# Gated linear attention and pooling block followed by sixteen routed experts

A Trainium2 kernel in Tile, and a series of changes to it. Each change is traced through the code, then its result is given.

The kernel mixes 16 tiles of 128 tokens by gated linear attention and causal pooling, adds the result to the residual in `out_proj`, and routes each token to experts. `split` cuts operands into float32r high and low parts on ScalarE and VectorE, and TensorE forms the products in eight PSUM banks handed out by `bank`, two for `mm` and one for each other tag. In the expert loop, rows of `hn_dram` are gathered by indirect DMA, transposed and passed through `gate_up` or `gate_rows` and then `down`; each part, but for the last expert's, is scatter-added into `oe`, and `oe` rows of earlier experts are gathered back onto `RT[e]`. `square`, `finish` and `scale_out` then normalise `RT[e]` in place and store it to `out`. Tracked tile accesses order most of this, `must_follow` adds waits, `queued_after` adds queue order, and `add_oe` and `store` remove tracked ties with `tc.declare_no_dep`.

## The inputs

The reference program's inputs, by name, type and shape:

~~~text
x: float32 [1, 2048, 1024]
meta_tokens: float32 [16, 1024]
norm_mix_w: float32 [1, 1024]
w_in: float32 [1, 1024, 2064]
w_gate_up: float32 [1, 16, 256]
b_gate: float32 [1, 256]
gla_norm_w: float32 [1, 128]
pool_w: float32 [1, 4, 128, 128]
pool_scale: float32 [1, 512]
w_out: float32 [1, 1024, 1024]
norm_ffn_w: float32 [1, 1024]
w_router_group: float32 [1, 1024, 4]
b_router_group: float32 [1, 4]
w_router_expert: float32 [1, 1024, 16]
b_router_expert: float32 [1, 16]
w_expert_gate: float32 [1, 16, 1024, 256]
w_expert_up: float32 [1, 16, 1024, 256]
w_expert_down: float32 [1, 16, 256, 1024]
final_norm_w: float32 [1024]
~~~

## The kernel

This version passes the check below. Parts that the changes do not touch are left out, as marked.

~~~python
import numpy as np
from contextlib import ExitStack
import concourse.bass as bass
import concourse.bacc as _bacc
import concourse.tile as _tile
from concourse import mybir
F32 = mybir.dt.float32
F32R = mybir.dt.float32r
BF = mybir.dt.bfloat16
I32 = mybir.dt.int32
AF = mybir.ActivationFunctionType
OP = mybir.AluOpType
AX = mybir.AxisListType
PSUM = bass.MemoryType.PSUM
DRAM = bass.MemoryType.DRAM
NT = 16
D = 1024
KB = 8
NMETA = 16
NE = 16
EPS = 1e-6
SCALE = 2.0 ** 26
CAP = 320
MEDIUM = 288
SMALL = 256
MID = 5
LARGE = 10
EARLY = 13
FIRST = 2
OOB = 4096.0
GB, RB = 6, 6
WRB = 5
def newton_rstd(nc, pool, name, ms, n, p=128, out=None):
    y = pool.tile([128, n], F32, name=f"{name}_y")[:p]
    t = pool.tile([128, n], F32, name=f"{name}_t")[:p]
    r = pool.tile([128, n], F32, name=f"{name}_r")[:p] if out is None else out
# ... lines 37 to 46 left out
def seed_rstd(nc, pool, ms, n, p=128):
    V = nc.vector
    y = pool.tile([128, n], F32, name="sr_y", bufs=3)[:p]
    t = pool.tile([128, n], F32, name="sr_t", bufs=3)[:p]
# ... lines 51 to 61 left out
def body(ctx, tc, I, O):
    nc = tc.nc
    V = nc.vector
    out = O["out"]
    per = ctx.enter_context(tc.tile_pool(name="per", bufs=1))
    dram = ctx.enter_context(tc.tile_pool(name="dram", bufs=1, space=DRAM))
    psum = ctx.enter_context(tc.tile_pool(name="psum", bufs=1, space=PSUM))
    raw = ctx.enter_context(tc.tile_pool(name="raw", bufs=3))
    c1 = ctx.enter_context(ExitStack())
    st = c1.enter_context(tc.tile_pool(name="st", bufs=1))
    we = c1.enter_context(tc.tile_pool(name="we", bufs=2))
    sl = c1.enter_context(tc.tile_pool(name="sl", bufs=1))
    wk = c1.enter_context(tc.tile_pool(name="wk", bufs=2))
    def bank(tag, shape=(128, 512)):
        return psum.tile(list(shape), F32, name=tag, bufs=2 if tag == "mm" else 1)
    def must_follow(ins, earlier):
        for o_ in earlier:
            tc.add_manual_dep(ins.ins, o_.ins.name,
                              mybir.DependencyInfo(mybir.DependencyClass.Sync, mybir.DependencyReason.DATA),
                              reason="rows written through indices")
    def queued_after(ins, earlier):
        tc.add_manual_dep(ins.ins, earlier.ins.name,
                          mybir.DependencyInfo(mybir.DependencyClass.NoSync, mybir.DependencyReason.DATA),
                          reason="order in the queue")
    def load_raw(src):
        r = raw.tile([128, 1024], F32, name="raw")
        nc.sync.dma_start(r, src)
        return r
    def split_scaled(hi, lo, src, s):
        return (nc.scalar.activation(hi, src, AF.Copy, scale=s),
                V.scalar_tensor_tensor(lo, src, s, hi.bitcast(F32), op0=OP.mult, op1=OP.subtract))
    def split(hi, lo, src, eng=None):
        return (nc.scalar.activation(hi, src, AF.Copy),
                (eng or V).tensor_tensor(lo, src, hi.bitcast(F32), op=OP.subtract))
    WP = [[per.tile([128, 1024], F32R, name=f"ws{k}{h}") for h in range(2)] for k in range(KB // 2)]
    WS = [[WP[k // 2][h][:, (k % 2) * 512:(k % 2) * 512 + 512] for h in range(2)] for k in range(KB)]
    WB = [[per.tile([128, 1060], F32R, name=f"wb{k}{h}") for h in range(2)] for k in range(KB)]
    nc.scalar.preload_act_table_set("natural_log_exp_and_others")
    X, R = {}, {}
    def load_x(t):
        xt = we.tile([128, KB, 128], F32, name="xt", bufs=1)
        nc.sync.dma_start(xt, I["xT"][t - 1])
        return xt
    def split_x(t, xt):
        c = slice(16 + 128 * ((t + 1) % 2), 144 + 128 * ((t + 1) % 2))
        X[t] = XH[:, :, c], XL[:, :, c]
        split(*X[t], xt)
    XM = st.tile([128, KB, 48], F32R, name="XM")
    XH = st.tile([128, KB, 272], F32R, name="XH")
    XL = st.tile([128, KB, 272], F32R, name="XL")
    vecs = per.tile([128, 3, KB], F32, name="vecs")
    nc.scalar.dma_start(vecs, I["vecs"])
    nm, nf, gn = vecs[:, 0, :], vecs[:, 1, :], vecs[:, 2, 0:1]
    ident = per.tile([128, 128], F32, name="ident")
# ... lines 116 to 118 left out
    caus_f = st.tile([128, 128], F32, name="caus_f")
# ... lines 120 to 123 left out
    def iota(name, n, step, base=0, pm=0, pool=per):
        a = pool.tile([128, n], F32, name=name)
        nc.gpsimd.iota(a, pattern=[[step, n]], base=base, channel_multiplier=pm, allow_small_or_imprecise_dtypes=True)
        return a
    iota16 = iota("iota16", 16, 1)
    FIXED = 2
    def by_expert(name, fixed, rest):
        a = sl.tile([128, 16], F32, name=name)
        nc.gpsimd.memset(a[:, :FIXED], fixed)
        nc.gpsimd.memset(a[:, FIXED:], rest)
        return a
# ... lines 135 to 141 left out
    counts = sl.tile([128, 16], F32, name="counts")
    place = per.tile([128, 16], F32, name="place")
    expert_at = per.tile([128, 16], I32, name="expert_at")
    desc4 = iota("desc4", 4, -1, base=4, pool=sl)
    tok_all = iota("tok_all", NT, 128, pm=1)
    ones_b = per.tile([128, 128], BF, name="ones_b")
    V.memset(ones_b, 1.0)
    before_b = per.tile([128, 128], BF, name="before_b")
    V.tensor_tensor(before_b, caus_f, ident, op=OP.subtract)
    sv_all = per.tile([128, NT, 8], F32, name="sv_all")
    nc.gpsimd.memset(sv_all, 0.0)
    tab = per.tile([128, 48, 8], I32, name="tab")
# ... lines 154 to 159 left out
    table = dram.tile([48 * 128, 8], I32, name="table")
    table_fill = nc.gpsimd.dma_start(table.rearrange("(p n) w -> p n w", n=48), tab)
    hn_dram = dram.tile([NT * 128, D], F32, name="hn_dram")
    oe = dram.tile([NT * 128, D], F32, name="oe")
    tab2 = dram.tile([128, 8], I32, name="tab2")
    y_dram = dram.tile([NT, 128, 512], F32, name="y_dram")
    reset = st.tile([128, 4, 64], F32, name="reset")
    V.memset(reset, 1.0)
    V.memset(reset[:, :, 0:1], 0.0)
    rstd_all = st.tile([128, NT + 1], F32, name="rstd_all")
    nrstd_all = st.tile([128, NT + 1], F32, name="nrstd_all")
    rl_all = sl.tile([128, NT, 20], F32, name="rl_all")
    r0 = st.tile([128, KB, 20], F32, name="r0")
    wgu = st.tile([17, 256], F32, name="wgu")
    bias_r = sl.tile([128, 20], F32, name="bias_r")
    wr = st.tile([128, KB, 20], F32, name="wr")
    wr2 = st.tile([128, KB, 52], F32R, name="wr2")
    pw = st.tile([128, 4, 128], F32, name="pw")
    scratch = [st.tile([128, 1536], F32, name="scr0"), st.tile([128, 1280], F32, name="scr1")]
# ... lines 179 to 182 left out
    UT = [a[:, 0:1088].rearrange("p (g t) -> p g t", g=4) for a in scratch]
    sc = st.tile([128, 4, 128], F32, name="sc")
    GA = [st.tile([17, 128], F32, name=f"ga{i}") for i in range(2)]
    S = [st.tile([128, 2, 128], F32, name=f"S{i}") for i in range(2)]
    acc = [sl.tile([128, 16], BF, name=f"acc{i}") for i in range(2)]
    rec = [sl.tile([128, 2, 8], I32, name=f"rec{i}") for i in range(3)]
# ... lines 189 to 196 left out
    def late_constants():
        nc.gpsimd.dma_start(wgu, I["wgu"])
        nc.gpsimd.dma_start(bias_r, I["rbias"].partition_broadcast(128))
        nc.gpsimd.dma_start(wr, I["wr"])
        nc.gpsimd.dma_start(pw, I["pw"])
        V.tensor_tensor(wr, wr, vecs[:, 1, :, None].to_broadcast([128, KB, 20]), op=OP.mult)
        V.tensor_tensor(pw, pw, vecs[:, 2, 1:5, None].to_broadcast([128, 4, 128]), op=OP.mult)
        V.tensor_copy(wr2[:, :, 20:32], iota16[:, None, 0:1].to_broadcast([128, KB, 12]))
        queued_after(split(wr2[:, :, 0:20], wr2[:, :, 32:52], wr)[0], marks[2])
    oe_ops, table_ops, out_ops = [], [], []
    marks = {}
    def load_rstd(t, load_after=(), square_after=None):
        n = 128 if t else NMETA
        xn = wk.tile([128, D], F32, name="xn")
        must_follow(nc.sync.dma_start(xn[:n], I["xn"][t - 1] if t else I["mn"]), load_after)
        sq = wk.tile([128, D], BF, name="sq", bufs=1)
        ss = wk.tile([128, 1], F32, name="ss")
# ... lines 214 to 216 left out
        ms = wk.tile([128, 1], F32, name="ms")
# ... lines 218 to 220 left out
    GROUPS = ((0, 0, 512), (1, 0, 512), (1, 512, 786), (1, 786, 1060))
    GROUPS_META = ((0, 0, 256), (1, 0, 264), (1, 264, 528))
    def proj_evac(t, i, p, after=None):
        def meta(dst, src):
            o_ = nc.scalar.activation(dst[:m], src[:m], AF.Copy, scale=rs)
            if after:
                must_follow(o_, after)
            V.scalar_tensor_tensor(dst[:m], src[32:48], rs, dst[:m], op0=OP.mult, op1=OP.add)
        m = 128 if t else NMETA
        rs = rstd_all[:m, t:t + 1]
        if i == 0:
            if t:
                kq = we.tile([128, 512], F32, name="kq")
                marks[t] = nc.scalar.activation(kq, p, AF.Copy, scale=rs)
                v = we.tile([128, 512], F32, name="v")
            else:
                kq = we.tile([128, 512], F32, name="kq0", tag="o2", bufs=1)
                meta(kq[:, :256], p[:, :256])
                v = wk.tile([128, 512], F32, name="v0", tag="y")
            g = we.tile([128, 16], F32, name="g") if t else kq[:, 256:272]
            G = e = None
            if t:
                G = wk.tile([128, 512], F32, name="G")
                e = we.tile([128, 512], F32, name="e", bufs=1)
# ... lines 245 to 281 left out
    def proj(t):
        for i, g in enumerate(GROUPS):
            p = bank(("mm", "mm", "m2", "mm")[i])
            for k in range(KB):
                proj_k(t, k, g, p)
            proj_evac(t, i, p)
# ... lines 288 to 305 left out
    def gla(t):
# ... lines 307 to 312 left out
        for b in range(2 if meta else 4):
            nc.tensor.transpose(tp[:, b, :n], kq[:n, b * 128:(b + 1) * 128], ident[:n, :n])
        zg = bank("zg")
        nc.tensor.transpose(zg[0:16, 256:256 + n], g[:n], ident[:n, :n])
        V.tensor_copy(ga[0:16, :n], zg[0:16, 256:256 + n])
# ... lines 318 to 321 left out
        def wt(i):
            return scratch[0][:, i * 256:i * 256 + 256].rearrange("p (f t) -> p f t", f=2)[:, :, :n]
        la = wt(0)
        nc.scalar.activation(la, z, AF.Abs)
        nc.scalar.activation(la, la, AF.Exp, scale=-1.0)
        nc.scalar.activation(la, la, AF.Ln, bias=1.0)
        l2 = wt(1)
# ... lines 329 to 336 left out
        E1, E2, ke = wt(3), wt(4), wt(5)
        nc.scalar.activation(E1, b_, AF.Exp, scale=1.0 / 16.0)
        nc.scalar.activation(E2, b_, AF.Exp, scale=-1.0 / 16.0)
        if meta:
            V.tensor_mul(ke, tp[:, 0:2, :n], E2)
            V.tensor_tensor(ke, ke, E1[:, :, n - 1:n].to_broadcast([128, 2, n]), op=OP.mult)
        else:
# ... lines 344 to 353 left out
            V.tensor_tensor(ke, kx[:, :, 0:2, :].rearrange("p f c t -> p f (c t)"),
                            E1[:, :, 127:128].to_broadcast([128, 2, 128]), op=OP.mult)
        tk = bank("tp", (128, 2, 128))
        for f in range(2):
            nc.tensor.transpose(tk[:n, f, :], ke[:, f, :], ident)
        keT = we.tile([128, 2, 128], F32, name="keT", bufs=1)
        nc.scalar.activation(keT[:n], tk[:n], AF.Copy)
        if not meta:
            sp = bank("sp", (128, 4, 128))
            for f in range(2):
                kf = kx[:, f, :, :].rearrange("p c t -> p (c t)")
                nc.tensor.matmul(sp[:, 2 * f:2 * f + 2, 64:128], kf[:, 0:128], qz[:, f, :, 0, :], start=True, stop=True)
                nc.tensor.matmul(sp[:, 2 * f:2 * f + 2, 0:64], kf[:, 128:256], qz[:, f, :, 1, :], start=True, stop=True)
            V.copy_predicated(sc, caus[:, None, :].to_broadcast([128, 4, 128]), sp)
            o = bank("o", (128, 4, 128))
            for h in range(4):
                f, hh = divmod(h, 2)
# ... lines 371 to 373 left out
        if t < NT:
            ds = bank("ds", (128, 2, 256))
            for f in range(2):
                nc.tensor.matmul(ds[:, f, :], keT[:n, f, :], v[:n, f * 256:(f + 1) * 256], start=True, stop=True)
            if not meta:
                d2 = we.tile([128, 2], F32, name="d2")
                V.tensor_tensor(d2, E1[:, :, 63], E1[:, :, 127], op=OP.mult)
            for f in range(2):
                for h in range(2):
                    hp = slice(64 * h, 64 * h + 64)
                    dsh = ds[hp, f, h * 128:(h + 1) * 128]
                    if meta:
                        V.tensor_copy(Sn[hp, f, :], dsh)
# ... lines 387 to 390 left out
        o2 = we.tile([128, 4, 128], F32, name="o2", bufs=1)
        nc.scalar.activation(o2, o, AF.Square)
        so = we.tile([128, 4], F32, name="so")
        V.tensor_reduce(so, o2, axis=AX.X, op=OP.add)
        mo = we.tile([128, 4], F32, name="mo")
        V.tensor_scalar(mo, so, 1.0 / 128, EPS, op0=OP.mult, op1=OP.add)
        ro = newton_rstd(nc, we, "ro", mo, 4)
        y = wk.tile([128, 4, 128], F32, name="y")
# ... lines 399 to 402 left out
    def r0_part(jb):
        ps = bank("m2", (128, 256))
        for c in range(4):
            if c % 2 == 0:
                r = load_raw(I["woT"][jb, c // 2])
            h = wk.tile([128, 512], F32R, name="yh")
            l = wk.tile([128, 512], F32R, name="yL")
            queued_after(split(h, l, r[:, c % 2 * 512:c % 2 * 512 + 512])[0], marks[jb + 4])
            for d in range(2):
                k, cs = 2 * c + d, slice(d * 256, d * 256 + 256)
# ... lines 413 to 415 left out
        rt = we.tile([128, 256], F32, name="r0t", bufs=1)
        V.tensor_copy(rt[:52], ps[:52])
        pt = bank("m2", (128, 2, 52))
        for a in range(2):
            nc.tensor.transpose(pt[:, a, :], rt[:52, a * 128:(a + 1) * 128], ident[:52, :52])
# ... lines 421 to 423 left out
    def pool_weights():
        for k in range(KB):
            if k % 2 == 0:
                r = load_raw(I["wpool"][k // 2])
            split_scaled(WS[k][0], WS[k][1], r[:, k % 2 * 512:k % 2 * 512 + 512], nm[:, k:k + 1])
    def out_weights(ks):
        for k in ks:
            r = load_raw(I["wout"][k])
            if k >= 4:
                for c0, c1_, src in ((0, 512, r[:, :512]), (512, 1024, r[:, 512:]), (1024, 1044, r0[:, k, :])):
                    split_scaled(WB[k][0][:, c0:c1_], WB[k][1][:, c0:c1_], src, gn)
                continue
            for a, (c0, c1_) in enumerate(((0, 512), (512, 778), (778, 1044))):
                p = bank(("sp", "o", "ds")[a])
                nc.tensor.matmul(p[:, :min(c1_, 1024) - c0], pw[:, k, :], r[:, c0:min(c1_, 1024)], start=True, stop=True)
                if a == 2:
                    nc.tensor.matmul(p[:, 246:266], pw[:, k, :], r0[:, k, :], start=True, stop=True)
                split(WB[k][0][:, c0:c1_], WB[k][1][:, c0:c1_], p[:, :c1_ - c0])
    def load_pair(p):
        for t in (2 * p + 1, 2 * p + 2):
            split_x(t, load_x(t))
        rows = bank("tp")
        for t, c, n in ((0, 0, NMETA), (2 * p + 1, 16, 128), (2 * p + 2, 144, 128)):
            if t or not p:
                nc.tensor.transpose(rows[:, c:c + n], rstd_all[:n, t:t + 1].to_broadcast([n, 128]), ident[:n, :n])
        rb = we.tile([128, 272], F32, name="rb", bufs=1)
        c = 16 if p else 0
        nc.scalar.activation(rb[:, c:], rows[:, c:272], AF.Copy)
        X["rb"] = rb
    def load_rows(t):
        xn = wk.tile([128, D], F32, name="xn")
        nc.sync.dma_start(xn, I["xn"][t - 1])
        yl = we.tile([128, 512], F32, name="v")
        nc.sync.dma_start(yl, y_dram[t - 1])
        X[t] = xn, yl
    def pool_pair(p, between=None):
# ... lines 460 to 464 left out
        for b0 in range(0, 4, w):
            if between:
                between(b0)
            ps = bank("mm")[:, :w * n].rearrange("p (b t) -> p b t", b=w)
            for b in range(w):
                c = slice((b0 + b) * 128, (b0 + b) * 128 + 128)
# ... lines 471 to 475 left out
    def mix_y(t):
        yl = X[t][1]
        ty = bank("zg", (128, 4, 128))
        for b in range(4):
            nc.tensor.transpose(ty[:, b, :], yl[:, b * 128:(b + 1) * 128], ident)
        yh = wk.tile([128, 4, 128], F32R, name="yh")
        yL = wk.tile([128, 4, 128], F32R, name="yL")
        split(yh, yL, ty)
        X[t] = X[t] + (yh, yL)
    def pool_mix(t):
        if len(X[t]) == 2:
            mix_y(t)
        o = 128 * ((t + 1) % 2)
        ut = UT[(t - 1) // 2 % 2][:, :, o:o + 144]
        s2 = we.tile([128, 4, 144], F32, name="s2", tag="kq")
        V.tensor_add(s2[:, :, 2:144], ut[:, :, 2:144], ut[:, :, 1:143])
        s4 = we.tile([128, 3, 144], F32, name="s4", tag="e", bufs=1)
        V.tensor_add(s4[:, :, 4:144], s2[:, 1:4, 4:144], s2[:, 1:4, 2:142])
        s8 = we.tile([128, 2, 144], F32, name="s8", tag="keT", bufs=1)
        V.tensor_add(s8[:, :, 8:144], s4[:, 1:3, 8:144], s4[:, 1:3, 4:140])
        s16 = we.tile([128, 128], F32, name="s16", bufs=1)
        V.tensor_add(s16, s8[:, 1, 16:144], s8[:, 1, 8:136])
        pd = we.tile([128, 4, 128], F32, name="pd", tag="o2", bufs=1)
        for gi, sw in enumerate((s2[:, 0, 16:144], s4[:, 0, 16:144], s8[:, 0, 16:144], s16)):
            V.scalar_tensor_tensor(pd[:, gi, :], sw, 0.5 ** (gi + 1), ut[:, gi, 16:144], op0=OP.mult, op1=OP.subtract)
        ph = wk.tile([128, 4, 128], F32R, name="ph", tag="G")
        pl = wk.tile([128, 4, 128], F32R, name="pl", tag="y")
        split(ph, pl, pd)
        X[t] = X[t] + (ph, pl)
    OUT, added, picked = {}, [None] * 3, [None]
    def out_proj(t, a):
        xn, _, yh, yL, ph, pl = X[t]
        if a == 0:
            OUT[t] = (wk.tile([128, 20], F32, name="lg"), wk.tile([128, 3], F32, name="s3"),
                      wk.tile([128, D], BF, name="sq", bufs=1))
        lg, s3, sq = OUT[t]
        c = slice(a * 348, a * 348 + 348)
        p = bank(("sp", "o", "ds")[a])
        for k in (4, 5, 6, 7, 0, 1, 2, 3):
            h, l = (ph[:, k, :], pl[:, k, :]) if k < 4 else (yh[:, k - 4, :], yL[:, k - 4, :])
# ... lines 516 to 519 left out
        xs = xn[:, a * 348:a * 348 + n]
        added[a] = V.tensor_add(xs, p[:, :n], xs)
        nc.scalar.activation(sq[:, a * 348:a * 348 + n], xs, AF.Square, accum_out=s3[:, a:a + 1])
        if a == 2:
            V.tensor_add(lg, p[:, 328:348], rl_all[:, t - 1, :])
    def route_pick(t):
        T = lambda n, w, dt=F32: wk.tile([128, w], dt, name=n)
# ... lines 527 to 535 left out
        def first(out_, src, m):
            V.scalar_tensor_tensor(sc4, src, m, desc4, op0=OP.is_equal, op1=OP.mult)
            V.tensor_reduce(m4, sc4, axis=AX.X, op=OP.max)
            V.tensor_scalar(out_, sc4, m4, None, op0=OP.is_equal)
        V.tensor_reduce(gm, lg[:, 0:4], axis=AX.X, op=OP.max)
        first(ohg, lg[:, 0:4], gm)
        et = wk.tile([128, 4, 4], F32, name="et")
        V.tensor_tensor(et, el0, ohg[:, None, :].to_broadcast([128, 4, 4]), op=OP.mult)
        el, m1, m2, oh1, oh2, el2 = T("el", 4), T("m1", 1), T("m2_", 1), T("oh1", 4), T("oh2", 4), T("el2", 4)
        V.tensor_reduce(el, et, axis=AX.X, op=OP.add)
        V.tensor_reduce(m1, el, axis=AX.X, op=OP.max)
        first(oh1, el, m1)
        V.scalar_tensor_tensor(el2, oh1, -3.0e38, el, op0=OP.mult, op1=OP.add)
        V.tensor_reduce(m2, el2, axis=AX.X, op=OP.max)
        first(oh2, el2, m2)
        E = wk.tile([128, 2, 4, 4], F32, name="E")
        for j, oh in enumerate((oh1, oh2)):
# ... lines 553 to 555 left out
        A = T("A", 16, BF)
        V.tensor_tensor(A, Ef[:, 0], Ef[:, 1], op=OP.add)
        nc.scalar.activation(xn, xn, AF.Copy, scale=r)
        nc.scalar.dma_start(hn_dram[(t - 1) * 128:t * 128, :], xn)
        OUT[t] = lg, r, gm, m1, m2, Ef, A, xn
    def route_rest(t):
        T = lambda n, w, dt=F32: wk.tile([128, w], dt, name=n)
# ... lines 563 to 650 left out
    def rank_experts():
        n = NE - FIXED
        key = wk.tile([128, 16], F32, name="v16")
        V.scalar_tensor_tensor(key, counts, 16.0, iota16, op0=OP.mult, op1=OP.subtract)
        sq = wk.tile([128, 512], F32, name="sq", bufs=1)
# ... lines 656 to 664 left out
        at = wk.tile([128, 16], F32, name="t1")
        V.tensor_reduce(at[:, FIXED:], g, axis=AX.X, op=OP.add)
        V.tensor_copy(expert_at[:, FIXED:], at[:, FIXED:])
    DW = [[WB[4 + f][h][:, :1024] for h in range(2)] for f in range(2)]
# ... lines 669 to 676 left out
    def expert(e):
        if e < FIXED:
            return slice(e, e + 1)
        if e not in at_place:
            at_place[e] = nc.values_load(expert_at[0:1, e:e + 1], engines=(mybir.EngineType.SP,), min_val=0, max_val=NE - 1,
                                         skip_runtime_bounds_check_because="a permutation of the experts")
        return bass.ds(at_place[e], 1)
    def gate_slot(e, k):
        return WS[k] if e % 2 == 0 else [WB[k // 2][h][:, (k % 2) * 512:(k % 2) * 512 + 512] for h in range(2)]
    def load_chunks(n, pool=None):
        ops = []
        while len(chunks) < min(n, len(stream)):
            kind, e, i = stream[len(chunks)]
            if pool and len(chunks) % WRB % 2:
                r = pool.tile([128, 1024], F32, name="wr", bufs=WRB - 3)
            else:
                r = raw.tile([128, 1024], F32, name="raw")
            ops.append(nc.sync.dma_start(r, I["wgu_e" if kind == "g" else "wd_e"][expert(e), i][0]))
            chunks.append(r)
        return ops
    done = [0]
    def split_chunk(eng=None):
        r = chunks[done[0]]
        kind, e, i = stream[done[0]]
        done[0] += 1
        if kind == "d":
            hi, lo = DW[i]
        else:
            hi, lo = WP[i] if e % 2 == 0 else (WB[i][h][:, :1024] for h in range(2))
        return split(hi, lo, r, eng)
# ... lines 707 to 726 left out
    def rest_weights(ks):
        for k in ks:
            r = load_raw(I["wrest"][k])
            for c0, c1_, src, s in ((0, 512, r[:, :512], nm),
                                    (512, 528, wgr[:, k, :16], nm),
                                    (528, 1040, r[:, 512:1024], nm),
                                    (1040, 1060, wgr[:, k, 16:], nf)):
                ops = split_scaled(WB[k][0][:, c0:c1_], WB[k][1][:, c0:c1_], src, s[:, k:k + 1])
        return ops[:1]
# ... lines 736 to 758 left out
    def before_block(b):
        out_weights((b,))
        if b == 3:
            mix_y(1)
# ... lines 763 to 792 left out
    rank = per.tile([128, NT], F32, name="rank")
    fbase = per.tile([128, 1], F32, name="fbase")
    nbi = per.tile([128, 1], I32, name="nbi")
    def left_by(mk, j):
        sq = mk.tile([128, D // 2], F32, name="sq")
        who = sq[:, 256:512].rearrange("p (t e) -> p t e", t=NT)
        full, lev = sq[:, 112:112 + NT], sv_all[:, :, 4 + 3 * j]
        V.tensor_tensor(who, sv_all[:, :, j:j + 1].to_broadcast([128, NT, NE]), iota16[:, None, :].to_broadcast([128, NT, NE]),
                        op=OP.is_equal)
        V.tensor_tensor(who, who, place[:, None, :].to_broadcast([128, NT, NE]), op=OP.mult)
        V.tensor_reduce(full, who, axis=AX.X, op=OP.add)
        for at in (LARGE, MID):
            V.scalar_tensor_tensor(lev, full, float(at), lev, op0=OP.is_ge, op1=OP.add)
        V.tensor_scalar(lev, lev, 3.0, None, op0=OP.is_ge)
    def count_left(mk):
        sq = mk.tile([128, D // 2], F32, name="sq")
# ... lines 809 to 817 left out
        V.tensor_copy(irb[:, 1, NT:], irf[:, 1, NT - 1:])
        rp = bank("ds", (128, NT + 1))
        nc.tensor.matmul(rp, before_b, irb[:, 0], start=True, stop=False)
        nc.tensor.matmul(rp, ones_b, irb[:, 1], start=False, stop=True)
# ... lines 822 to 826 left out
    with ExitStack() as c2:
        me = c2.enter_context(tc.tile_pool(name="me", bufs=1, reuse_waits="tile"))
        mk = c2.enter_context(tc.tile_pool(name="mk", bufs=1, reuse_waits="tile"))
        xh0 = me.tile([128, KB, CAP], F32R, name="xh0")
        xl0 = me.tile([128, KB, CAP], F32R, name="xl0")
        xh1 = me.tile([128, 2, CAP], F32R, name="xh1")
        xl1 = me.tile([128, 2, CAP], F32R, name="xl1")
        XE = [[(xh0[:, k, :], xl0[:, k, :]) for k in range(KB)],
              [tuple(WB[6 + k // 3][h][:, (k % 3) * CAP:(k % 3 + 1) * CAP] for h in range(2)) for k in range(6)]
              + [(xh1[:, k, :], xl1[:, k, :]) for k in range(2)]]
        HB = me.tile([128, 2, 2 * CAP], F32R, name="HB")
        tab_e = me.tile([128, 2, 2, 8], I32, name="tab_e")
        hidden_done, evicted, low, scaled, high = [None], [None], [None], [None], [None]
        part = (0, 2, 1)
        JS = [(0, 1, 2) if e < LARGE else (0, 1) for e in range(NE)]
        FROM = [0 if e < MID else 32 if e < LARGE else 64 for e in range(NE)]
        ROWS = [(128, 128, 64 - c0) for c0 in FROM]
        COLS = [(64, 192, c0) for c0 in FROM]
        XG, RT = {0: {}, 1: {}}, {}
        def ind(out_, in_, idx, scatter, add=False):
            off = bass.IndirectOffsetOnAxis(ap=idx, axis=0)
            kw = {"compute_op": OP.add} if add else {}
            return nc.gpsimd.indirect_dma_start(
                out=out_, out_offset=off if scatter else None, in_=in_, in_offset=None if scatter else off,
                bounds_check=(out_ if scatter else in_).shape[0] - 1, oob_is_err=False, **kw)
        def col(e, j, w, f=False):
            return (tabf if f else tab)[:ROWS[e][j], NE * part[j] + e, w:w + 1]
        short = [me.tile([128, D], F32, name=f"xs{i}") for i in range(2)]
        for x in short:
            V.memset(x[64:128], 0.0)
        def row_tile(own=False):
            return mk.tile([128, D], F32, name="xr", bufs=RB) if own else me.tile([128, D], F32, name="xg", bufs=GB - 2)
        def gather(e):
            XG[e] = [row_tile(), row_tile(), short[e % 2]]
            return [ind(XG[e][j][:ROWS[e][j]], hn_dram, col(e, j, 0), False) for j in JS[e]]
        def transposes(e, k, js=None, after=None):
            js, cols, rows = js or JS[e], COLS[e], ROWS[e]
            p = bank(("tp", "zg")[k % 2])
            for j in sorted(js, key=lambda j: cols[j]):
                t_ = nc.tensor.matmul(p[:, cols[j]:cols[j] + 128], XG[e][j][:, k * 128:(k + 1) * 128], ident,
                                      start=True, stop=True, is_transpose=True, skip_group_check=True)
                if after:
                    must_follow(t_, [after])
            c0, c1_ = min(cols[j] for j in js), max(cols[j] + rows[j] for j in js)
            xh, xl = XE[e % 2][k]
            low[0] = split_scaled(xh[:, c0:c1_], xl[:, c0:c1_], p[:, c0:c1_], nf[:, k:k + 1])[1]
        def split_hidden(hb, h, c0, c1_):
            hi = hb[:, CAP:]
            nc.scalar.activation(hi[:, c0:c1_], h[:, c0:c1_], AF.Copy)
            o = max(c0, 64)
            hidden_done[0] = V.tensor_tensor(hb[:, o - 64:c1_ - 64], h[:, o:c1_], hi[:, o:c1_].bitcast(F32), op=OP.subtract)
            if c0 < 64:
                hidden_done[0] = V.tensor_tensor(hb[:, CAP - 64:CAP - c0], h[:, c0:64], hi[:, c0:64].bitcast(F32), op=OP.subtract)
        def gate_up(e, between):
            c0, c1_ = FROM[e], CAP
            for f in range(2):
                ps = []
                for b in range(2):
                    p = bank(("mm", "m2")[f * b])
                    c = slice(b * 256 + f * 128, b * 256 + f * 128 + 128)
                    for k in range(KB):
# ... lines 888 to 895 left out
                with tc.high_priority():
                    h = me.tile([128, CAP], F32, name="h")
# ... lines 898 to 901 left out
        def gate_rows(e, j, tag, between=None):
            n, p, c = ROWS[e][j], bank(tag), COLS[e][j]
            for k in range(KB):
                if between:
                    between(k)
                wh, wl = gate_slot(e, k)
                xh, xl = (x[:, c:c + n] for x in XE[e % 2][k])
                nc.tensor.matmul(p[:n], xh, wh, start=(k == 0), stop=False)
                nc.tensor.matmul(p[:n], xl, wh, start=False, stop=False)
                gate_ops[k] = nc.tensor.matmul(p[:n], xh, wl, start=False, stop=(k == KB - 1))
            return e, j, p
        def hidden_rows(e, j, p, after=None):
            n, o = ROWS[e][j], CAP + COLS[e][j]
            h = me.tile([128, CAP], F32, name="h")[:n, :256]
            nc.scalar.activation(h, p[:n, :256], AF.Silu)
            o_ = V.tensor_tensor(h, p[:n, 256:], h, op=OP.mult)
            if after:
                queued_after(o_, after)
            t = bank(("zg", "zg", "tp")[j], (128, 2, 256))
            for f in range(2):
                nc.tensor.transpose(t[:, f, :n], h[:, f * 128:f * 128 + 128], ident[:n, :n])
            high[0], hidden_done[0] = split(HB[:, :, o:o + n], HB[:, :, j * 128:j * 128 + n], t[:, :, :n])
        def add_oe(e, ins, gathers):
            for pe, o_ in oe_ops:
                if pe < 0 or (gathers and pe < e) or (not gathers and pe == 100 + e == 99 + NE):
                    must_follow(ins, [o_])
                else:
                    tc.declare_no_dep(ins.ins, o_.ins, reason="rows of other tokens")
            oe_ops.append((100 + e if gathers else e, ins))
        def down(e, js=None):
            js, rows, cols = js or JS[e], ROWS[e], COLS[e]
            ahead = e == NE - 1
            if e not in RT:
                RT[e] = short if e == LARGE else [row_tile(True) for j in JS[e]]
            tags = ("sp", "o", "ds", "m2") if e >= LARGE else ("sp", "o", "ds", "tp", "zg", "m2") if e else ("mm", "mm", "ds", "m2", "ds", "m2")
            units = [(j, a, bank(tags[2 * j + a])) for j in js for a in range(2)]
            def mms(u, f):
                j, a, p = u
                c = slice(a * 512, a * 512 + 512)
                dh, dl = DW[f][0][:, c], DW[f][1][:, c]
                o = CAP + cols[j]
                hh, hl = HB[:, f, o:o + rows[j]], HB[:, f, j * 128:j * 128 + rows[j]]
                if j < 2:
                    p = p[:rows[j]]
                    nc.tensor.matmul(p, hh, dh, start=(f == 0), stop=False)
                    nc.tensor.matmul(p, hl, dh, start=False, stop=False)
                    nc.tensor.matmul(p, hh, dl, start=False, stop=(f == 1))
                else:
                    nc.tensor.matmul(p, HB[:, f, CAP - 64:CAP + 64], dh, start=(f == 0), stop=False, skip_group_check=True)
                    nc.tensor.matmul(p[:rows[2]], hh, dl, start=False, stop=(f == 1), skip_group_check=True)
            def evac(u):
                j, a, p = u
                n, c = rows[j], slice(a * 512, a * 512 + 512)
                x, w = RT[e][j][:n, c], col(e, j, 3, True)
                if ahead:
                    V.scalar_tensor_tensor(x, p[:n], w, x, op0=OP.mult, op1=OP.add)
                    sq = mk.tile([128, D], BF, name="sq")
                    nc.scalar.activation(sq[:n, c], x, AF.Square, accum_out=SL[e % 2][:n, j, a:a + 1])
                    if (e, j) == (NE - 1, 0):
                        V.tensor_tensor(short[0][:, c], x, fw[:, c], op=OP.mult)
                else:
                    evicted[0] = nc.scalar.activation(x, p[:n], AF.Copy, scale=w)
                if j == 2:
                    V.scalar_tensor_tensor(x, p[128 - n:], w, x, op0=OP.mult, op1=OP.add)
                x = RT[e][j]
                if a and e < NE - 1:
                    add_oe(e, ind(oe, x[:n], col(e, j, 1), True, add=not ahead), False)
                if a and e and not ahead:
                    add_oe(e, ind(x[:n], oe, col(e, j, 2), False, add=True), True)
                if a and (e, j) == (NE - 1, 1):
                    for i in range(2):
                        finish_row(e, i)
            for u in units:
                mms(u, 0)
            for u in units:
                mms(u, 1)
                evac(u)
        def square(e, j, after=None):
            n = ROWS[e][j]
            sq = mk.tile([128, D], BF, name="sq")
            s_ = nc.scalar.activation(sq[:n], RT[e][j][:n], AF.Square, accum_out=SS[e % 2][:n, part[j]:part[j] + 1])
            if after:
                queued_after(s_, after)
            else:
                must_follow(s_, hidden_done)
        def scale_out(e, j, r):
            n, x = ROWS[e][j], RT[e][j]
            o_ = V.scalar_tensor_tensor(x[:n], x[:n], r[:n], fw[:n], op0=OP.mult, op1=OP.mult)
            store(e, j, x)
            return o_
        def store(e, j, x):
            s_ = ind(out, x[:ROWS[e][j]], col(e, j, 2), True)
            for o_ in out_ops:
                tc.declare_no_dep(s_.ins, o_.ins, reason="rows of other tokens")
            out_ops.append(s_)
        def finish(e, after=None):
            ms = mk.tile([128, 3], F32, name="ms", bufs=2)
            o_ = V.scalar_tensor_tensor(ms, SS[e % 2], SCALE / D, tabf.rearrange("p (j e) w -> p j e w", e=NE)[:, :, e, 4], op0=OP.mult, op1=OP.add)
            if after:
                queued_after(o_, after)
            r = seed_rstd(nc, mk, ms, 3)
            return [lambda j=j: scale_out(e, j, r[:, part[j]:part[j] + 1]) for j in JS[e]]
        def finish_row(e, j):
            n = ROWS[e][j]
            q = SL[e % 2][:n, j]
            ms = mk.tile([128, 1], F32, name="msl", bufs=3)[:n]
            V.tensor_scalar(ms, q[:, 0:1], SCALE / D, col(e, j, 4, True), op0=OP.mult, op1=OP.add)
            V.scalar_tensor_tensor(ms, q[:, 1:2], SCALE / D, ms, op0=OP.mult, op1=OP.add)
            r = seed_rstd(nc, mk, ms, 1, n)
            if (e, j) != (NE - 1, 0):
                return scale_out(e, j, r)
            x = short[0]
            nc.scalar.activation(x, x, AF.Copy, scale=r)
            store(e, j, x)
        by_place = tab.rearrange("p (j e) w -> p j e w", e=NE)
        table_by = table.rearrange("(p j e) w -> p j e w", j=3, e=NE)
        def load_places(lo, hi, which):
            must_follow(nc.sync.dma_start(by_place[:, :, lo:hi], table_by[:, :, which]), table_ops)
        def fix_words(lo, hi, at):
            n = hi - lo
            w = tabf.rearrange("p (j e) w -> p j e w", e=NE)[:, :, lo:hi]
            sq = mk.tile([128, D // 2], F32, name="sq")
# ... lines 1024 to 1038 left out
        for e in range(2):
            for j in (0, 2):
                XG[e][j] = short[e] if j == 2 else row_tile()
                ind(XG[e][j][:ROWS[e][j]], hn_dram[:EARLY * 128], tab_e[:ROWS[e][j], part[j], e, 0:1], False)
        for e in range(2):
            XG[e][1] = row_tile()
        with tc.high_priority():
            for k in range(KB):
                transposes(0, k, (0, 2), added[0])
        early = [gate_rows(0, 0, "mm"), gate_rows(0, 2, "mm", lambda k: k < 6 or transposes(1, k - 6, (0, 2)))]
        must_follow(picked[0], [gate_ops[6]])
        for k in range(4):
            must_follow(split_chunk()[1], [routed])
            load_chunks(min(8 + k, 10))
        for k in range(2, KB):
            transposes(1, k, (0, 2))
        load_places(0, FIXED, slice(0, FIXED))
        for e in range(FIXED, NE):
            load_places(e, e + 1, expert(e))
        first_rows = [ind(XG[e][1], hn_dram, col(e, 1, 0), False) for e in range(2)]
        gather(2)
        fw = mk.tile([128, D], F32, name="fw")
        must_follow(nc.sync.dma_start(fw, I["fnw"].partition_broadcast(128)), first_rows)
        SL = [mk.tile([128, 2, 2], F32, name=f"SL{i}") for i in range(2)]
        SS = [mk.tile([128, 3], F32, name=f"SS{i}") for i in range(2)]
        for i in range(2):
            V.memset(SS[i], 1.0)
        def early_rest(k):
            if k < 2:
                for op in split_chunk():
                    must_follow(op, [routed])
            if k in (1, 2):
                hidden_rows(*early[k - 1])
            if k >= 4:
                for i in range(2 * k - 8, 2 * k - 6):
                    transposes(0, i, (1,))
        early_1 = [gate_rows(1, 0, "sp"), gate_rows(1, 2, "o", early_rest)]
        fix_words(0, FIXED, iota16)
        down(0, (0, 2))
        for e in range(NE):
            def between(i):
                if e + 1 < NE and i % 2 == 0:
                    for k in range(i, i + 2):
                        transposes(e + 1, k, None if e else (1,))
                if e == 1 and i in (2, 6):
                    fix_words(*((2, 9) if i == 2 else (9, 16)), place)
                if e == 0:
# ... lines 1086 to 1088 left out
                else:
                    if done[0] < len(stream) and (i < 2 if e == NE - 1 else i in (0, 1, 2, 3, 4, 6)):
                        gate = stream[done[0]][0] == "g"
                        for op in split_chunk():
                            if gate:
                                must_follow(op, hidden_done)
                        load_chunks(done[0] + WRB, mk)
                if e > LARGE + 1 and i == 2:
                    for scale in finish(e - 2, low[0]):
                        scaled[0] = scale()
                if e == NE - 1 and i == 1:
                    RT[e] = [row_tile(True) for j in JS[e]]
                    for j in JS[e]:
                        add_oe(e, ind(RT[e][j][:ROWS[e][j]], oe, col(e, j, 0), False), True)
            if e == NE - 1:
                first = gate_rows(e, 0, "mm", between)
                rest = []
                def between_last(k):
                    if k == 1:
                        with tc.high_priority():
                            hidden_rows(*first, scaled[0])
                    if k == 2:
                        for j in JS[e - 1]:
                            square(e - 1, j, high[0])
                        rest.extend(finish(e - 1, hidden_done[0]))
                        rest.pop(0)()
                second = gate_rows(e, 1, "mm", between_last)
                with tc.high_priority():
                    hidden_rows(*second)
                queued_after(rest[0](), hidden_done[0])
                down(e, (0,))
                down(e, (1,))
                break
            if e > 1:
                gate_up(e, between)
            else:
                late_rows = gate_rows(e, 1, "mm", between)
                for todo in (early_1 if e else []) + [late_rows]:
                    hidden_rows(*todo)
            if e + 3 < NE:
                gather(e + 3)
            late = e > LARGE
            if e > 1 and not late:
                for j in JS[e - 1]:
                    square(e - 1, j)
            down(e, None if e else (1,))
            if late:
                for j in JS[e - 1]:
                    square(e - 1, j, evicted[0])
            elif e > 1:
                for scale in finish(e - 1):
                    scale()
            if e in (3, 5):
                left_by(mk, (e - 3) // 2)
            if e == 7:
                count_left(mk)
    nb = nc.values_load(nbi[0:1, 0:1], min_val=0, max_val=NT, skip_runtime_bounds_check_because="a sum of sixteen zeros and ones")
    with tc.For_i(0, nb) as _:
        with ExitStack() as c3:
            fk = c3.enter_context(tc.tile_pool(name="fk", bufs=1))
            rinit = fk.tile([128, 8], I32, name="rinit")
# ... lines 1150 to 1154 left out
            rc = fk.tile([128, NT, 8], I32, name="rc2")
# ... lines 1156 to 1161 left out
            ixf = fk.tile([128, NT], F32, name="ixf")
            in_ = fk.tile([128, NT], F32, name="in_")
# ... lines 1164 to 1167 left out
            ixi = fk.tile([128, NT], I32, name="ixi")
# ... lines 1169 to 1174 left out
            ti = fk.tile([128, 8], I32, name="ti")
            tf = ti.bitcast(F32)
            nc.gpsimd.dma_start(ti, tab2)
            x = fk.tile([128, D], F32, name="fx")
# ... lines 1179 to 1181 left out
            cw = fk.tile([128, 16], F32, name="cw")
            cv = fk.tile([128, 16], F32, name="cv")
# ... lines 1184 to 1187 left out
            xT = fk.tile([128, KB, 128], F32, name="fxT")
            for k in range(KB):
                p = bank(("tp", "zg")[k % 2])
                nc.tensor.transpose(p[:, :128], x[:, k * 128:(k + 1) * 128], ident)
                nc.scalar.activation(xT[:, k, :], p[:, :128], AF.Copy, scale=nf[:, k:k + 1])
            for e in range(16):
                wg = fk.tile([128, KB, 512], F32, name="fwg", bufs=2)
                for k in range(KB):
                    nc.sync.dma_start(wg[:, k, :], I["wgu_e"][e, k // 2, :, k % 2 * 512:k % 2 * 512 + 512])
                wd = fk.tile([128, 2, D], F32, name="fwd", bufs=2)
                nc.sync.dma_start(wd, I["wd_e"][e].rearrange("f p d -> p f d"))
                hT = fk.tile([128, 2, 128], F32, name="fhT", bufs=2)
                for f in range(2):
                    ps = []
                    for b in range(2):
                        p = bank(("mm", "m2")[f * b])
                        for k in range(KB):
                            c0 = b * 256 + f * 128
# ... lines 1206 to 1209 left out
                for a in range(2):
                    c = slice(a * 512, a * 512 + 512)
                    p = bank(("sp", "o")[a])
                    for f in range(2):
                        nc.tensor.matmul(p, hT[:, f, :], wd[:, f, c], start=(f == 0), stop=(f == 1))
                    V.scalar_tensor_tensor(x[:, c], p, cw[:, e:e + 1], x[:, c], op0=OP.mult, op1=OP.add)
            ft = fk.tile([128, D], F32, name="ft")
            ss = fk.tile([128, 1], F32, name="fss")
# ... lines 1218 to 1257 left out
def kernel(**inputs):
# ... lines 1259 to 1261 left out
    for name, a in layout(inputs).items():
        arrays[f"in_{name}_dram"] = a
        aps[name] = nc.dram_tensor(f"in_{name}_dram", a.shape, mybir.dt.from_np(a.dtype), kind="ExternalInput").ap()
    out = nc.dram_tensor("out_0_dram", (1, NT * 128, D), F32, kind="ExternalOutput").ap()
# ... lines 1266 to 1271 left out
~~~

## The check

Each version is built for the chip and then run in the instruction-level simulator with its race detector on. The run must end, and the outputs must be finite and agree with the reference within bounds. A version can fail by a data race (a PSUM bank conflict among them), a semaphore race, a deadlock, NaN or inf, wrong values, a read of memory that it has not written, or a refusal by the build. The simulator fills memory that was never written with NaN and refuses most reads of bytes that still belong to an earlier tile. Tile gives a tile its slot at its first write; tiles of one tag take their slots in the order in which the code first writes them, while other ready work may be reordered; a deadlock over slots is found when the kernel is built.

## Change 1, to the kernel above

~~~diff
--- before.py
+++ after.py
@@ -928,7 +928,7 @@
                 else:
                     tc.declare_no_dep(ins.ins, o_.ins, reason="rows of other tokens")
             oe_ops.append((100 + e if gathers else e, ins))
-        def down(e, js=None):
+        def down(e, js=None, behind=None):
             js, rows, cols = js or JS[e], ROWS[e], COLS[e]
             ahead = e == NE - 1
             if e not in RT:
@@ -965,7 +965,11 @@
                     V.scalar_tensor_tensor(x, p[128 - n:], w, x, op0=OP.mult, op1=OP.add)
                 x = RT[e][j]
                 if a and e < NE - 1:
-                    add_oe(e, ind(oe, x[:n], col(e, j, 1), True, add=not ahead), False)
+                    stored = behind() if behind and j == JS[e][-1] else None
+                    to_oe = ind(oe, x[:n], col(e, j, 1), True, add=not ahead)
+                    if stored:
+                        queued_after(to_oe, stored)
+                    add_oe(e, to_oe, False)
                 if a and e and not ahead:
                     add_oe(e, ind(x[:n], oe, col(e, j, 2), False, add=True), True)
                 if a and (e, j) == (NE - 1, 1):
@@ -1128,14 +1132,22 @@
             if e + 3 < NE:
                 gather(e + 3)
             late = e > LARGE
+            amid = MID < e < LARGE
             if e > 1 and not late:
-                for j in JS[e - 1]:
+                for j in JS[e - 1][:2 if amid else 3]:
                     square(e - 1, j)
-            down(e, None if e else (1,))
+            def store_last():
+                square(e - 1, JS[e - 1][-1], evicted[0])
+                n, last = len(out_ops), oe_ops[-1][1]
+                for scale in finish(e - 1):
+                    scale()
+                queued_after(out_ops[n], last)
+                return out_ops[-1]
+            down(e, None if e else (1,), store_last if amid else None)
             if late:
                 for j in JS[e - 1]:
                     square(e - 1, j, evicted[0])
-            elif e > 1:
+            elif e > 1 and not amid:
                 for scale in finish(e - 1):
                     scale()
             if e in (3, 5):
~~~

For experts 6 to 9, the last square, finish and the stores of expert e - 1 move into down(e), before its last scatter-add into oe, with queue-order edges. Two things are to be checked: whether the queued_after edges form no cycle with the waits of add_oe, and whether all parts of SS[(e - 1) % 2] are written before finish reads them.

In `store_last`, `last` is the gather of part 1 of expert e, and `queued_after(out_ops[n], last)` puts the first of three stores behind it. `to_oe` of part 2 follows the last store. `add_oe` makes a gather wait for entries with `pe < 0` or `pe < e`, and none of these stores waits for `to_oe`, so the edges run one way. `JS[e - 1][:2]` is (0, 1), filling columns 0 and 2 of `SS[(e - 1) % 2]`; `store_last` squares part 2 into column 1 before `finish(e - 1)`. Both places hold.

The next line, `ind(x[:n], oe, col(e, j, 2), False, add=True)`, writes the 32 rows of `x` that `to_oe` reads. Its `add_oe` call meets the entry with `pe` equal to e, so `tc.declare_no_dep` drops the tie between the two. Only `to_oe` is held behind `stored`. The gather needs just `x` and earlier experts' scatters, so it enters the queue while square, `finish` and three scalings still hold `to_oe` back.

`to_oe` then reads `x` with no wait on the gather's write. The Trainium skill's DMA page says queue position does not guarantee that an earlier write has landed, so this is a data race.

Verdict: it fails with a data race.

Result: the version failed with a data race.

~~~text
RaceCondition: Single-core race (core 0)
READ(xr_10756) without proper synchronization with prior op WRITE(xr_10756) that updates DMASW5_49 to 304, but this READ only waited on DMASW5_49 >= 288. Both are SDMA packets (numbered per (queue, engine) ring, over the whole run, in the order their producers registered them): prior is packets on SWDGE queue 0 (qPoolDynamic) engines 0,1,2,3,4,5,6,7,8,9,10,11,12,13,14,15 (#149 on engine 0); current is packets on SWDGE queue 0 (qPoolDynamic) engines 0,1,2,3,4,5,6,7,8,9,10,11,12,13,14,15 (#153 on engine 0): same ring (engine 0), but no packet from #149 up to (not including) #153 carries DMB, and [cut]
[cut]
~~~

## Change 2, to the kernel above

~~~diff
--- before.py
+++ after.py
@@ -928,7 +928,7 @@
                 else:
                     tc.declare_no_dep(ins.ins, o_.ins, reason="rows of other tokens")
             oe_ops.append((100 + e if gathers else e, ins))
-        def down(e, js=None):
+        def down(e, js=None, behind=None):
             js, rows, cols = js or JS[e], ROWS[e], COLS[e]
             ahead = e == NE - 1
             if e not in RT:
@@ -965,9 +965,16 @@
                     V.scalar_tensor_tensor(x, p[128 - n:], w, x, op0=OP.mult, op1=OP.add)
                 x = RT[e][j]
                 if a and e < NE - 1:
-                    add_oe(e, ind(oe, x[:n], col(e, j, 1), True, add=not ahead), False)
+                    stored = behind() if behind and j == JS[e][-1] else None
+                    to_oe = ind(oe, x[:n], col(e, j, 1), True, add=not ahead)
+                    if stored:
+                        queued_after(to_oe, stored)
+                    add_oe(e, to_oe, False)
                 if a and e and not ahead:
-                    add_oe(e, ind(x[:n], oe, col(e, j, 2), False, add=True), True)
+                    from_oe = ind(x[:n], oe, col(e, j, 2), False, add=True)
+                    add_oe(e, from_oe, True)
+                    if behind and stored:
+                        queued_after(from_oe, stored)
                 if a and (e, j) == (NE - 1, 1):
                     for i in range(2):
                         finish_row(e, i)
@@ -1044,7 +1051,7 @@
             XG[e][1] = row_tile()
         with tc.high_priority():
             for k in range(KB):
-                transposes(0, k, (0, 2), added[0])
+                transposes(0, k, (0, 2), added[1])
         early = [gate_rows(0, 0, "mm"), gate_rows(0, 2, "mm", lambda k: k < 6 or transposes(1, k - 6, (0, 2)))]
         must_follow(picked[0], [gate_ops[6]])
         for k in range(4):
@@ -1128,14 +1135,22 @@
             if e + 3 < NE:
                 gather(e + 3)
             late = e > LARGE
+            amid = MID < e < LARGE
             if e > 1 and not late:
-                for j in JS[e - 1]:
+                for j in JS[e - 1][:2 if amid else 3]:
                     square(e - 1, j)
-            down(e, None if e else (1,))
+            def store_last():
+                square(e - 1, JS[e - 1][-1], evicted[0])
+                n, last = len(out_ops), oe_ops[-1][1]
+                for scale in finish(e - 1):
+                    scale()
+                queued_after(out_ops[n], last)
+                return out_ops[-1]
+            down(e, None if e else (1,), store_last if amid else None)
             if late:
                 for j in JS[e - 1]:
                     square(e - 1, j, evicted[0])
-            elif e > 1:
+            elif e > 1 and not amid:
                 for scale in finish(e - 1):
                     scale()
             if e in (3, 5):
~~~

For experts 6 to 9, the last square, finish and stores of expert e - 1 move into down(e) with queue-order edges, and the first transposes follow added[1]. Two things are to be checked: whether the edges on to_oe and from_oe agree with the waits of add_oe and the RT tiles, and whether transposes behind added[1] leave the tensor queue free of a circular wait.

For e from 6 to 9, `to_oe` of part 2 needs `x` evacuated and the edge behind `stored`. `from_oe` needs both and, through `add_oe`, the scatters with `pe < e`. `tc.declare_no_dep` removes the tie between the pair, but `from_oe` is never ready first and stands second in the code on one GpSimd queue. The Trainium skill's DMA page states that on one queue of one engine, once a later descriptor completes, an earlier one has finished reading; both DMAs cover the same 32 rows of `x`, so `x` is read before the add, as for this pair in the kernel above. The first store follows `last`, the gather of part 1, and none of the three waits for `to_oe` or `from_oe`, so no circle forms. The `RB` = 6 slots hold `RT[e - 1]` and `RT[e]`, three each; the stores inside `down(e)` free three for a later `down`. Column 1 of `SS` is squared in `store_last`, and `not amid` leaves one `finish` per expert.

`added[1]` is the `V.tensor_add` of `out_proj(t, 1)`, which reads bank `o` and `xn`. The transposes of expert 0 write `tp` and `zg`, and `split_scaled` moves them into `xh0` and `xl0`. `out_proj` takes its activations from `X[t]` and its banks from `sp`, `o` and `ds`; `mix_y` made `yh` and `yL` through `zg`, but earlier in the code, so nothing leading to `added[1]` waits for these transposes.

Verdict: it passes the check.

Result: the version passed the check.

## Change 3, to the kernel above

~~~diff
--- before.py
+++ after.py
@@ -434,7 +434,7 @@
                     split_scaled(WB[k][0][:, c0:c1_], WB[k][1][:, c0:c1_], src, gn)
                 continue
             for a, (c0, c1_) in enumerate(((0, 512), (512, 778), (778, 1044))):
-                p = bank(("sp", "o", "ds")[a])
+                p = bank((("m2", "m2", "ds"), ("m2", "sp", "ds"), ("m2", "o", "ds"), ("m2", "o", "sp"))[k][a])
                 nc.tensor.matmul(p[:, :min(c1_, 1024) - c0], pw[:, k, :], r[:, c0:min(c1_, 1024)], start=True, stop=True)
                 if a == 2:
                     nc.tensor.matmul(p[:, 246:266], pw[:, k, :], r0[:, k, :], start=True, stop=True)
@@ -928,7 +928,7 @@
                 else:
                     tc.declare_no_dep(ins.ins, o_.ins, reason="rows of other tokens")
             oe_ops.append((100 + e if gathers else e, ins))
-        def down(e, js=None):
+        def down(e, js=None, behind=None):
             js, rows, cols = js or JS[e], ROWS[e], COLS[e]
             ahead = e == NE - 1
             if e not in RT:
@@ -1128,10 +1128,18 @@
             if e + 3 < NE:
                 gather(e + 3)
             late = e > LARGE
+            amid = MID < e < LARGE
             if e > 1 and not late:
-                for j in JS[e - 1]:
+                for j in JS[e - 1][:2 if amid else 3]:
                     square(e - 1, j)
-            down(e, None if e else (1,))
+            def store_last():
+                square(e - 1, JS[e - 1][-1], evicted[0])
+                n, last = len(out_ops), oe_ops[-1][1]
+                for scale in finish(e - 1):
+                    scale()
+                queued_after(out_ops[n], last)
+                return out_ops[-1]
+            down(e, None if e else (1,), store_last if amid else None)
             if late:
                 for j in JS[e - 1]:
                     square(e - 1, j, evicted[0])
~~~

The matmuls of out_weights take PSUM banks from a table; for experts 6 to 9 the square loop takes two parts, and store_last is passed to down as behind. Two things are to be checked: whether every part of SS[(e - 1) % 2] is written by square before finish(e - 1) reads it, and whether reuse of m2 within out_weights waits for the preceding split.

The diff changes `down` only in its signature; the body never uses `behind`, so `store_last` is never called. For e from 6 to 9, the loop over `JS[e - 1][:2]` squares parts 0 and 1, and `part = (0, 2, 1)` sends these to columns 0 and 2. Column 1 belongs to `square(e - 1, 2)`, which for these experts appears only in `store_last`. `elif e > 1:` still runs `finish(e - 1)`, which reads all three columns.

Column 1 was last written by expert 3 in `SS[1]` and by expert 4 in `SS[0]`. Experts 5 and 7 thus take expert 3's sums, and 6 and 8 take expert 4's. `scale_out` multiplies their 32 rows of part 2 by an `r` made from other rows' squares and stores them. The column is written memory and every access is ordered, so neither a race nor an unwritten read arises.

The `m2` tiles of `out_weights` have one slot, and each `p` is read by both halves of `split` before the next first write, so reuse waits as it must. What remains is the wrong scale on part 2 of experts 5 to 8, hence wrong values in `out`.

Verdict: it gives wrong values.

Result: the version gave wrong values.

~~~text
output 0 (1, 2048, 1024): relative error 3.116e+00 (under 2e-2 is asked for); farthest at (0, 1994, 627): -352.7870788574219 for -4.307126522064209
~~~

## Change 4, to the kernel above

~~~diff
--- before.py
+++ after.py
@@ -434,7 +434,7 @@
                     split_scaled(WB[k][0][:, c0:c1_], WB[k][1][:, c0:c1_], src, gn)
                 continue
             for a, (c0, c1_) in enumerate(((0, 512), (512, 778), (778, 1044))):
-                p = bank(("sp", "o", "ds")[a])
+                p = bank((("m2", "m2", "ds"), ("m2", "sp", "ds"), ("m2", "o", "ds"), ("m2", "o", "sp"))[k][a])
                 nc.tensor.matmul(p[:, :min(c1_, 1024) - c0], pw[:, k, :], r[:, c0:min(c1_, 1024)], start=True, stop=True)
                 if a == 2:
                     nc.tensor.matmul(p[:, 246:266], pw[:, k, :], r0[:, k, :], start=True, stop=True)
@@ -1044,7 +1044,7 @@
             XG[e][1] = row_tile()
         with tc.high_priority():
             for k in range(KB):
-                transposes(0, k, (0, 2), added[0])
+                transposes(0, k, (0, 2), added[1])
         early = [gate_rows(0, 0, "mm"), gate_rows(0, 2, "mm", lambda k: k < 6 or transposes(1, k - 6, (0, 2)))]
         must_follow(picked[0], [gate_ops[6]])
         for k in range(4):
~~~

The matmuls of out_weights take PSUM banks from a table indexed by k and a, and the first transposes of expert 0 follow added[1] instead of added[0]. Two things are to be checked: whether the new order of m2, sp, o and ds tiles leaves no circular wait for slots, and whether the high-priority transposes behind added[1] can run before picked[0] without a cycle.

The table gives the twelve products the tags `m2`, `m2`, `ds`; `m2`, `sp`, `ds`; `m2`, `o`, `ds`; `m2`, `o`, `sp`, with one slot per tag. The widths are 512, 266 and 246 + 20 = 266 columns, within the 512 of a bank. Each tile gets its matmuls from `pw`, `r` and `r0`, and `split` then reads it into `WB[k]` before the next `bank` call. Even the two successive `m2` tiles at k = 0 need only this: the second waits for the first `split`, which waits for its own matmul. `out_proj` later takes `sp`, `o` and `ds`, and no `split` in `out_weights` reads anything from `out_proj`. The slot waits all point back in the code.

`added[1]` is the add of `out_proj(t, 1)`. It reads bank `o` and `xn`, and the matmuls behind it take `ph`, `pl`, `yh` and `yL` from `X[t]`, none of them a routing result; `mix_y` fills `yh` and `yL` through `zg` earlier in the code. The chain runs from `added[1]` to the transposes into `tp` and `zg`, on to `xh0` and `xl0`, then `gate_ops[6]`, then `picked[0]`. No operand of `added[1]` comes from `picked[0]`, so no cycle closes, whatever the priority.

Verdict: it passes the check.

Result: the version passed the check.
